# A change to a kernel

A Trainium2 kernel in Tile. Each change is traced through the code before it is run; then its result is given, and at the end why.

## The inputs

From the reference program:

~~~python
D_MODEL = 1024
BATCH = 1
SEQ = 512
DEPTH = 2
CHUNK = 64
N_MIXERS = 2
N_LAYERS_A = (DEPTH + 1) // 2
N_LAYERS_B = DEPTH // 2
A_HEADS = 8
A_HEAD_DIM = 64
A_V_DIM = 2 * A_HEAD_DIM
Q_BLOCK = 128
T5_BUCKETS = 32
T5_MAX_DIST = 1024
B_HEADS = 16
B_HEAD_DIM = D_MODEL // B_HEADS
LEFT_CHUNKS = 8
BAND = (LEFT_CHUNKS + 1) * CHUNK
MAX_REL = 256
N_EXPERTS = 16
N_GROUPS = 4
E_PER_GROUP = N_EXPERTS // N_GROUPS
TOPK_GROUPS = 1
TOP_K = 2
D_FF_EXPERT = 512
NORM_EPS = 1e-6
NEG_INF = -1e30
kernel_name = "hybrid_diffattn_chunkattn_grouped_moe"
_drawn_inputs = setup_inputs
def setup_inputs(seed: int = 0) -> dict:
    key = jax.random.key(seed)
    ks = jax.random.split(key, 24)
    D, F, E = D_MODEL, D_FF_EXPERT, N_EXPERTS
    nrm = lambda k, shape, s: jax.random.normal(k, shape, jnp.float32) * s
    gain = lambda k, shape: 1.0 + 0.02 * jax.random.normal(k, shape, jnp.float32)
    return {
        "x": nrm(ks[0], (BATCH, SEQ, D), 1.0),
        "c": nrm(ks[1], (BATCH, D), 1.0),
        "ada_w": nrm(ks[2], (DEPTH, D, 6 * D), 0.5 * D ** -0.5),
        "ada_b": nrm(ks[3], (DEPTH, 6 * D), 0.01),
        "norm_mix_g": gain(ks[4], (DEPTH, D)),
        "norm_ffn_g": gain(ks[5], (DEPTH, D)),
        "t5_bias": nrm(ks[6], (T5_BUCKETS, A_HEADS), 0.2),
        "a_w_qkv": nrm(ks[7], (N_LAYERS_A, D, 3 * D), D ** -0.5),
        "a_q_gain": gain(ks[8], (N_LAYERS_A, A_HEAD_DIM)),
        "a_k_gain": gain(ks[9], (N_LAYERS_A, A_HEAD_DIM)),
        "a_lambda": nrm(ks[10], (N_LAYERS_A, 4, A_HEAD_DIM), 0.1),
        "a_subln_g": gain(ks[11], (N_LAYERS_A, A_V_DIM)),
        "a_w_o": nrm(ks[12], (N_LAYERS_A, D, D), D ** -0.5),
        "b_w_qkv": nrm(ks[13], (N_LAYERS_B, D, 3 * D), D ** -0.5),
        "b_q_gain": gain(ks[14], (N_LAYERS_B, B_HEAD_DIM)),
        "b_k_gain": gain(ks[15], (N_LAYERS_B, B_HEAD_DIM)),
        "b_rel_bias": nrm(ks[16], (N_LAYERS_B, B_HEADS, 2 * MAX_REL + 1), 0.2),
        "b_w_o": nrm(ks[17], (N_LAYERS_B, D, D), D ** -0.5),
        "router_w": nrm(ks[18], (D, E), D ** -0.5),
        "router_bias": nrm(ks[19], (E,), 0.01),
        "moe_w_gate": nrm(ks[20], (DEPTH, E, D, F), D ** -0.5),
        "moe_w_up": nrm(ks[21], (DEPTH, E, D, F), D ** -0.5),
        "moe_w_down": nrm(ks[22], (DEPTH, E, F, D), F ** -0.5),
    }
def setup_inputs(seed=0):
    import zlib
    import numpy as np
    out = dict(_drawn_inputs(seed))
    spreads = {}
    factors = {'norm_mix_g': 4.612,
     'a_q_gain': 7.605,
     'a_k_gain': 5.93,
     'a_subln_g': 3.519,
     'b_q_gain': 8.0,
     'b_k_gain': 8.0,
     'b_rel_bias': 4.97}
    for name, (base, spread) in spreads.items():
        noise = np.random.default_rng([zlib.crc32(name.encode()), seed]).standard_normal(out[name].shape)
        drawn = base * np.exp(spread * noise) if base else spread * noise
        out[name] = __import__('jax').numpy.asarray(drawn.astype(out[name].dtype))
    for name, factor in factors.items():
        out[name] = (out[name] * factor).astype(out[name].dtype)
    return out
~~~

## The kernel

This version passes the check below. Parts that the changes do not touch are left out, as marked.

~~~python
import math
from contextlib import ExitStack
from itertools import islice
import numpy as np
import concourse.bass as bass
import concourse.tile as tile
from concourse import mybir
from concourse._compat import with_exitstack
F32 = mybir.dt.float32
F32R = mybir.dt.float32r
BF = mybir.dt.bfloat16
F16 = mybir.dt.float16
I32 = mybir.dt.int32
AF = mybir.ActivationFunctionType
OP = mybir.AluOpType
AX = mybir.AxisListType
PSUM = bass.MemoryType.PSUM
DRAM = bass.MemoryType.DRAM
D = 1024
S = 512
NT = S // 128
NE = 16
FF = 512
# ... lines 24 to 29 stand in the diff
        self.nc, self.pool, self.tag, self.bufs = nc, pool, tag, bufs
        self.todo, self.ready, self.live = [], [], []
    def add(self, items):
        self.todo.extend(items)
        self.pump()
# ... lines 35 to 40 stand in the diff
                self.nc.sync.dma_start(s.rearrange("p (a b) -> p a b", b=a.shape[-1]), a)
            self.ready.append(t)
            self.live.append([t, False])
    def take(self):
        return self.ready.pop(0)
    def done(self, t):
        for v in self.live:
            if v[0] is t:
                v[1] = True
        while self.live and self.live[0][1]:
            self.live.pop(0)
        self.pump()
def run_streams(streams):
    live = [[g, float(tot), 0.0] for g, tot in streams]
    while live:
        s = min(live, key=lambda v: v[2] / v[1])
# ... lines 57 to 61 left out
def trunk_kernel(
# ... lines 63 to 67 left out
    router_w, router_bias, moe_w_gate, moe_w_up, moe_w_down,
    t5_onehot, out,
):
    nc = tc.nc
    V, A, P, G = nc.vector, nc.scalar, nc.tensor, nc.gpsimd
    ctx.enter_context(tc.manual_schedule())
    const = ctx.enter_context(tc.tile_pool(name="const", bufs=1))
    small = ctx.enter_context(tc.tile_pool(name="small", bufs=3))
    dram = ctx.enter_context(tc.tile_pool(name="dram", bufs=1, space=DRAM))
    ringp = ctx.enter_context(tc.tile_pool(name="ring", bufs=1))
    psum = ctx.enter_context(tc.tile_pool(name="psum", bufs=1, space=PSUM))
    def bank(tag, bufs):
        return psum.tile([128, 512], F32, tag=tag, name=tag, bufs=bufs)
    def bc_row(ap, off, n):
        return bass.AP(tensor=ap.tensor, offset=ap.offset + off, ap=[[0, 128], [1, n]])
    def col(ap, off, p, n=1):
        return bass.AP(tensor=ap.tensor, offset=ap.offset + off, ap=[[n, p], [1, n]])
    def flip(b):
        v = b.rearrange("p (t i) -> p t i", i=128)
        return bass.AP(tensor=v.tensor, offset=v.offset + 127, ap=[list(v.ap[0]), list(v.ap[1]), [-1, 128]])
    bg, fin_bg = [], []
    def bg_step(n=1, q=None):
        for _ in range(n):
# ... lines 91 to 112 left out
        G.tensor_scalar(m, src, scale, eps, op0=OP.mult, op1=OP.add)
        G.tensor_scalar(y.bitcast(I32), m.bitcast(I32), -0.5, float(0x5F3759DF), op0=OP.mult, op1=OP.add)
        for _ in range(3):
# ... lines 116 to 120 left out
    def rsqrt(n, src, scale, eps, later=None, out=None):
# ... lines 122 to 145 left out
    V.tensor_scalar(cth, cth, 1.0, None, op0=OP.add)
    V.reciprocal(cth, cth)
    V.tensor_mul(csil, ccol, cth)
    R_A = 3
    ring = Ring(nc, ringp, "ring", R_A)
# ... lines 151 to 162 left out
    BLOCKS = []
# ... lines 164 to 178 left out
    def mixer_items(l):
        items = []
# ... lines 181 to 186 left out
    ring.add([ada_item0(0, i) for i in range(4)] + [w_item(0, BLOCKS[0])] + [ada_item0(1, i) for i in range(4)]
             + mixer_items(0))
# ... lines 189 to 191 left out
    ssq = const.tile([128, NT, 2], F32)
    def square(t, nb, sq):
        A.activation(sq, xs[:, t, 512 * nb:512 * nb + 512], AF.Square, accum_out=ssq[:, t, nb:nb + 1])
    for t in range(NT):
        for nb in range(2):
            square(t, nb, bank("s", 2))
    jp = const.tile([128, 128], I32)
    G.iota(jp, pattern=[[1, 128]], base=0, channel_multiplier=-1)
    ident = const.tile([128, 128], F32)
    V.tensor_scalar(ident, jp, 0.0, None, op0=OP.is_equal)
    before = const.tile([128, 128], F16)
    V.tensor_scalar(before, jp, 0.0, None, op0=OP.is_gt)
    ones_b = const.tile([128, 128], F16)
    V.memset(ones_b, 1.0)
    ones_f = const.tile([128, 1], F32)
    V.memset(ones_f, 1.0)
    slot1 = const.tile([128, 128], BF)
    G.iota(slot1, pattern=[[1, 128]], base=1, channel_multiplier=0,
           allow_small_or_imprecise_dtypes=True)
    lower = const.tile([128, 4, 4], F32)
    V.memset(lower, 0.0)
    for e in range(1, 4):
        V.memset(lower[:, e, 0:e], 1.0)
    aux = const.tile([128, NT, NE, 5], BF)
    G.iota(aux[:, :, :, 0], pattern=[[128, NT], [0, NE]], base=-int(OOB), channel_multiplier=0,
# ... lines 217 to 222 stand in the diff
    G.dma_start(rb, bc_row(router_bias, 0, NE))
    gmix = const.tile([128, 2, 8], F32)
    gffn = const.tile([128, 2, 8], F32)
    for l in range(2):
        for o, g in ((gmix, norm_mix_g), (gffn, norm_ffn_g)):
            G.dma_start(o[:, l, :].rearrange("p (h j) -> p h j", j=4),
                        bass.AP(tensor=g.tensor, offset=g.offset + l * D, ap=[[4, 128], [512, 2], [1, 4]]))
    qg = const.tile([128, 2, 2], F32)
    for l, (a, b) in enumerate(((a_q_gain, a_k_gain), (b_q_gain, b_k_gain))):
        for h in range(2):
            G.dma_start(qg[64 * h:64 * h + 64, l, 0:1], col(a, 0, 64))
            G.dma_start(qg[64 * h:64 * h + 64, l, 1:2], col(b, 0, 64))
    gain = const.tile([128, 2, 1], F32)
    lambda_init = 0.8 - 0.6 * math.exp(0.0)
    subg = const.tile([128, 128], F32)
    G.dma_start(subg, bc_row(a_subln_g, 0, 128))
    lam2 = const.tile([128, 4], F32)
    nlam = const.tile([128, 1], F32)
    def gains(rws, lamb, lpr):
        V.tensor_copy(rw[:, :, :NE], rws)
        V.scalar_tensor_tensor(gain, qg[:, :, 0:1], 0.125, qg[:, :, 1:2], op0=OP.mult, op1=OP.mult)
        V.tensor_scalar(subg, subg, 1.0 - lambda_init, None, op0=OP.mult)
        V.tensor_mul(lpr[:, 0, :], lamb[:, 0, :], lamb[:, 1, :])
        V.tensor_mul(lpr[:, 1, :], lamb[:, 2, :], lamb[:, 3, :])
        V.tensor_reduce(lam2[:, 0:2], lpr, axis=AX.X, op=OP.add)
# ... lines 248 to 254 left out
    def split_half(raw, k, scale=None, eng=V):
# ... lines 256 to 293 left out
    def ada_first(h, i):
        raw = ring.take()
# ... lines 296 to 315 left out
    def ada_sum(l, g, v, w, last):
        first = 0 not in mod_ps
# ... lines 318 to 355 left out
        at = (((1, 2), (0, 0)), ((2, 2),), ((3, 0),))[g]
# ... lines 357 to 362 left out
    def first_parts(eng=G):
        raw = ring.take()
        parts = [split_half(raw, k, eng=eng) for k in range(2)]
        ring.done(raw)
        return parts
    def mixer(l, on_half, on_x, before_tail, tail_side, first):
        stk, st = ExitStack(), ExitStack()
        attk = stk.enter_context(tc.tile_pool(name="attk", bufs=1))
        att = st.enter_context(tc.tile_pool(name="att", bufs=1))
# ... lines 372 to 376 left out
        htp = hst.enter_context(tc.tile_pool(name="htp", bufs=1, side="right"))
# ... lines 378 to 388 left out
        if l == 0:
# ... lines 390 to 397 left out
            raw = ring.take()
            first = [split_half(raw, 0, eng=V)]
            cols_first(0)
        state = {}
        def load_split(i):
            raws, parts = [], []
            def piece(k):
                if k == 0:
                    raws.append(ring.take())
                raw = raws[0]
# ... lines 408 to 488 left out
                t = att.tile([128, 512], F32, tag="T", name="T", bufs=2 + 2 * l)
# ... lines 490 to 494 left out
        def post_qk(i, q, raw):
# ... lines 496 to 499 left out
            bg.append(lambda: V.tensor_reduce(ss, sq.rearrange("p t (h d) -> p (t h) d", d=64),
                                              axis=AX.X, op=OP.add))
# ... lines 502 to 505 left out
        def main_block(n):
            kind, i, q = BLOCKS[n]
            parts, _ = state["cur"]
# ... lines 509 to 511 left out
            side = []
# ... lines 513 to 515 left out
            if not nxt:
                side = list(tail_side)
# ... lines 518 to 529 left out
            if kind == "qkv":
                raw = (att if i == 2 else htp).tile([128, NT, 256], F32, tag="v" if i == 2 else "big", name="raw",
# ... lines 532 to 579 left out
        def flush_post():
# ... lines 581 to 583 left out
            i, q, raw = state.pop("post")
# ... lines 585 to 606 left out
        def att_stream(q):
# ... lines 608 to 610 left out
            def scores(pr, qt):
# ... lines 612 to 622 left out
                for m in range(2):
                    T = Tt[2 * q + pr, 0 if l == 0 else m]
# ... lines 625 to 682 left out
                on = att.tile([128, 4, 128], F32, tag="on", name="on", bufs=1)
# ... lines 684 to 735 left out
        idx = {b: n for n, b in enumerate(BLOCKS)}
        groups = []
        for q in range(4):
            groups.append([idx["qkv", i, q] for i in range(3)])
        groups.append([idx["wo", 0, q] for q in range(3)])
# ... lines 741 to 743 left out
        for n, ns in enumerate(groups):
# ... lines 745 to 747 left out
            if 1 <= n <= 4:
                streams.append((att_stream(n - 1), att_cost()))
            if n == 3:
                while ada_tot:
                    ada_tot.pop()()
                while pe_bg:
                    pe_bg.pop(0)()
                state["g1"] = att.tile([128, D], F32, tag="g1", name="g1", bufs=1)
                G.dma_start(state["g1"], bc_row(modd, l * 6 * D + 2 * D, D))
            run_streams(streams)
            for _ in main:
                pass
            flush_post()
            if n == 4:
                state["finish_b"](*state.pop("fin"))
            if n == 3:
                hst.close()
# ... lines 765 to 789 stand in the diff
        hs = dram.tile([S, D], F32, name=f"hs{l}")
        xb = dram.tile([S, D], F32, name=f"xb{l}")
        srw = small.tile([128, NE], F32, tag="srw", name="srw", bufs=2)
        rstd = small.tile([128, NT], F32, tag="rstd", name="rstd", bufs=2)
        T = {}
        def before_tail():
            T["ring"] = Ring(nc, mst.enter_context(tc.tile_pool(name="mring", bufs=1, side="right")), "mring", R_M)
            T["ss"] = small.tile([128, NT, 2], F32, tag="ssx", name="ssx")
            ring.add([a for _, a, w in items if w == 0])
            T["ring"].add([a for _, a, w in items if w == 1])
# ... lines 800 to 823 stand in the diff
            T["rwa"] = p.tile([128, 8, 32], F32, name="rwa")
            V.tensor_mul(T["rwa"], rw, mcol[:, l, 3, :, None].to_broadcast([128, 8, 32]))
            m = p.tile([128, NE, 8], F32, name="rwm")
            V.tensor_mul(m.rearrange("p e j -> p j e"), rw[:, :, 0:NE], mcol[:, l, 2, :, None].to_broadcast([128, 8, NE]))
            V.tensor_reduce(srw, m, axis=AX.X, op=OP.add)
            T["lg"] = bank("o", 1)
        def on_half(t, nb, ps):
            A.activation(ps, xs[:, t, 512 * nb:512 * nb + 512], AF.Square, accum_out=T["ss"][:, t, nb:nb + 1])
        def on_cols(t, k):
            if k == 0:
                T["hT"] = T["p"].tile([128, 8, 128], F32, name="hTr", tag="hTr", bufs=1)
            b = bank("tr", 2)
            for j in range(4):
                P.transpose(b[:, 128 * j:128 * j + 128], xs[:, t, 512 * k + j:512 * k + 512:4], ident)
            if t == NT - 1:
                A.activation(T["hT"][:, 4 * k:4 * k + 4, :], b, AF.Copy)
            else:
                V.tensor_copy(T["hT"][:, 4 * k:4 * k + 4, :], b)
        def on_row(t):
            last = t == NT - 1
            for o in rsqrt1(T["ss"][:, t, 0:1], T["ss"][:, t, 1:2], rstd[:, t:t + 1], V if last else G):
                o()
            h = T["p"].tile([128, D], F32, tag="h", name="h", bufs=3)
# ... lines 847 to 861 left out
        def on_x(t, nb):
            if t + nb == 0:
                on_start()
            elif nb:
# ... lines 866 to 868 left out
                T["keep"] = lambda: nc.sync.dma_start(xb[128 * t:128 * t + 128, :], xs[:, t, :])
                if t < NT - 1:
                    T.pop("keep")()
# ... lines 872 to 874 left out
            if t == NT:
                on_router(NT - 1)
                T["lsb"] = T["p"].tile([128, 128], F32, name="lsb")
                A.activation(T["lsb"], T["lg"][:, 0:128], AF.Copy)
                late.pop(0)()
        ast, tail = mixer(l, on_half, on_x, before_tail, 2 * [lambda: split_next(G)], first)
        T["ring2"] = Ring(nc, rst.enter_context(tc.tile_pool(name="mring2", bufs=1, side="right")), "mring2", R_N)
        T["ring2"].add([a for _, a, w in items if w == 2])
        T["p"] = tp.enter_context(tc.tile_pool(name="trans", bufs=1, side="right"))
        for _ in tail:
            pass
        lgb = bank("tr", 2)
        P.transpose(lgb[:, 0:128], T["lsb"], ident)
        sc = small.tile([128, NT, NE], F32, tag="sc", name="sc", bufs=1)
        E4 = [128, NT, NE]
        V.tensor_tensor(sc, lgb[:, 0:128].rearrange("p (t e) -> p t e", e=32)[:, :, :NE],
                        rstd[:, :, None].to_broadcast(E4), op=OP.mult)
        V.tensor_tensor(sc, sc, srw[:, None, :].to_broadcast(E4), op=OP.add)
        A.activation(sc, sc, AF.Exp, scale=-1.0)
# ... lines 894 to 902 stand in the diff
        tmp = sst.enter_context(tc.tile_pool(name="tmp", bufs=1))
        V.tensor_scalar(sc, sc, 1.0, None, op0=OP.add)
        V.reciprocal(sc, sc)
        sel = tmp.tile(E4, F32, name="sel")
        V.tensor_tensor(sel, sc, rb[:, None, :].to_broadcast(E4), op=OP.add)
        s4 = sel.rearrange("p t (g e) -> p (t g) e", e=4)
        def beats(src, n):
            sh = [128, n, 4, 4]
            d = tmp.tile(sh, F32, name=f"d{n}")
            eq = tmp.tile(sh, F32, name=f"eq{n}")
            i0, i1 = src[:, :, None, :].to_broadcast(sh), src[:, :, :, None].to_broadcast(sh)
            rk = rt.tile([128, n, 4], F32, name=f"rk{n}")
            return rk, [
                lambda: V.tensor_tensor(d, i0, i1, op=OP.subtract),
                lambda: V.scalar_tensor_tensor(eq, d, 0.0, lower[:, None, :, :].to_broadcast(sh),
                                               op0=OP.is_equal, op1=OP.mult),
                lambda: V.scalar_tensor_tensor(eq, d, 0.0, eq, op0=OP.is_gt, op1=OP.add),
                lambda: V.tensor_reduce(rk, eq, axis=AX.X, op=OP.add)]
# ... lines 921 to 928 left out
        V.tensor_reduce(gs.rearrange("p t g -> p (t g)"), pr6, axis=AX.X, op=OP.max)
# ... lines 930 to 934 left out
        rk_ops[3]()
        rkg_ops[3]()
        top = tmp.tile([128, 16, 4], F32, name="top")
        V.tensor_scalar(top, rk, 2.0, None, op0=OP.is_lt)
        rg_b = rkg.rearrange("p t g -> p (t g)")[:, :, None].to_broadcast([128, 16, 4])
        Mb = rt.tile(E4, F16, name="Mb")
        V.scalar_tensor_tensor(Mb.rearrange("p t (g e) -> p (t g) e", e=4), rg_b, 0.0, top,
                               op0=OP.is_equal, op1=OP.mult)
        b = bank("tr", 2)
        P.matmul(b[:, 0:64], before, Mb.rearrange("p t e -> p (t e)"), start=True, stop=False)
        for t in range(NT - 1):
            P.matmul(b[:, NE * (t + 1):64].rearrange("p (t e) -> p t e", e=NE), ones_b,
                     Mb[:, t:t + 1, :].to_broadcast([128, NT - 1 - t, NE]), start=False, stop=(t == NT - 2))
# ... lines 948 to 960 stand in the diff
                c = slice(0 if i is not None else 1, 4 if w is not None else 1)
                P.matmul(b[:, c], rows[:, t, :], a[:, t, c], start=(t == 0), stop=(t == NT - 1 and i is None))
                if i is not None:
                    P.matmul(b[:, 0:1], rows[:, t, :], a[:, t, 4:5], start=False, stop=(t == NT - 1))
            if i is not None:
# ... lines 966 to 973 stand in the diff
            G.memset(t, 0.0)
        def gather(e):
# ... lines 976 to 984 stand in the diff
        sst.close()
        mp = mst.enter_context(tc.tile_pool(name="moe", bufs=1))
# ... lines 987 to 1014 stand in the diff
                P.transpose(b[:, 128 * t:128 * t + 128], oneh[-e][:, t, :], ident)
            spread[e] = mp.tile([128, NT, 128], F32R, tag=f"spread{e - PAIR[0]}", name="spread")
            A.activation(spread[e], b, AF.Copy)
        hgT, gps, ups, he, heT = {}, {}, {}, {}, {}
        def turned(src, k):
            b = bank("tr", 2)
            for j in range(4):
                P.transpose(b[:, 128 * j:128 * j + 128], src[:, 512 * k + j:512 * k + 512:4], ident)
            return b
        def t_row(b, i, f):
            A.activation(f, b[:, 128 * (i % 4):128 * (i % 4) + 128], AF.Identity,
                         scale=mcol[:, l, 3, i:i + 1], bias=mcol[:, l, 2, i:i + 1])
        def t_parts(src, step=4):
            hi = mp.tile([128, 8, 128], F32R, tag="hgTh", name="hgTh")
            lo = mp.tile([128, 8, 128], F32R, tag="hgTl", name="hgTl")
            for k in range(2):
                b = turned(src, k)
                f = mp.tile([128, 4, 128], F32, tag="hgTf", name="hgTf")
                for j in range(0, 4, step):
                    r, s = slice(j, j + step), slice(4 * k + j, 4 * k + j + step)
                    for i in range(j, j + step):
                        t_row(b, 4 * k + i, f[:, i, :])
# ... lines 1037 to 1042 stand in the diff
            return d
# ... lines 1044 to 1051 stand in the diff
                    w = slice(512 * j, 512 * j + 512)
                    three(b, lhs[0][:, 2 * k + j, :], lhs[1][:, 2 * k + j, :], wh[:, w], wl[:, w],
# ... lines 1054 to 1061 stand in the diff
        def act2(t, u, pool):
            V.scalar_tensor_tensor(t, t, 0.5, u, op0=OP.mult, op1=OP.mult)
            return t
        def evac_y(w, banks, y):
            for nb in range(2):
                s = slice(512 * nb, 512 * nb + 512)
# ... lines 1068 to 1097 stand in the diff
                            slot_sums(oho, ax4, ixo, wso)
                            G.indirect_dma_start(out=hgo, out_offset=None, in_=hs,
                                                 in_offset=bass.IndirectOffsetOnAxis(ap=ixo, axis=0),
                                                 bounds_check=S - 1, oob_is_err=False)
                            for k in range(2):
                                b = turned(hgo, k)
                                for i in range(4 * k, 4 * k + 4):
                                    t_row(b, i, hTo[:, i, :])
                            gb, ub = bank("mm", 2), bank("s", 2)
# ... lines 1107 to 1113 stand in the diff
                                for nb in range(2):
                                    P.matmul(ob[nb], heTo[:, j, :], piece(2, j, nb), start=(j == 0), stop=(j == 3))
                            scatter(ixo, evac_y(wso, ob, yo))
        def load_rows():
            for t in range(NT):
                nc.sync.dma_start(xs[:, t, :], xb[128 * t:128 * t + 128, :])
        TILES = [(t, nb) for nb in range(2) for t in range(NT)]
        ysplit, cb = {}, {}
        def split_y(e, banks):
            y = mp.tile([128, D], F32, tag="y", name="y", bufs=2)
            hi = wsp.tile([128, D], F32R, tag="whi", name="whi")
            lo = wsp.tile([128, D], F32R, tag="wlo", name="wlo")
            for nb in range(2):
                s = slice(512 * nb, 512 * nb + 512)
                V.scalar_tensor_tensor(y[:, s], banks[nb], wsl[:, e:e + 1], g2[:, s], op0=OP.mult, op1=OP.mult)
                A.activation(hi[:, s], y[:, s], AF.Copy)
                V.tensor_sub(lo[:, s], y[:, s], hi[:, s].bitcast(F32))
            ysplit[e] = (hi, lo)
        def combine(e, tiles):
            for c in tiles:
                t, nb = c
                if e == PAIR[0]:
                    n = TILES.index(c) // 2
                    cb[c] = bank(("mm", "s", "tr", "o" if c == TILES[6] else "ada")[n], 2 if n < 3 else 1)
                for k in range(2):
                    P.matmul(cb[c], spread[e][:, t, :], ysplit[e][k][:, 512 * nb:512 * nb + 512],
                             start=(e == PAIR[0] and k == 0), stop=(e == PAIR[1] and k == 1))
# ... lines 1141 to 1147 stand in the diff
            if e in (5, 7):
# ... lines 1149 to 1155 stand in the diff
            gather(e)
# ... lines 1157 to 1196 stand in the diff
                w = slice(512 * nb, 512 * nb + 512)
# ... lines 1198 to 1217 stand in the diff
            combine(PAIR[1], [c])
            t, nb = c
            s = slice(512 * nb, 512 * nb + 512)
            V.tensor_add(xs[:, t, s], xs[:, t, s], cb.pop(c))
            if l == 0:
                square(t, nb, mp.tile([128, 512], F32, tag="th", name="sq", bufs=2))
            else:
                nc.sync.dma_start(out.rearrange("b (t p) d -> p (b t) d", p=128)[:, t, s], xs[:, t, s])
        first = first_parts() if l == 0 else None
        rst.close()
        mst.close()
def _t5_onehot():
    rel = np.arange(RELW) - S
    nb, mx = 16, 8
    n = np.abs(rel)
    nf = np.maximum(n, 1).astype(np.float32)
    large = mx + (np.log(nf / np.float32(mx)) / np.float32(math.log(1024 / mx)) * np.float32(nb - mx)).astype(np.int32)
    b = np.where(rel > 0, nb, 0) + np.where(n < mx, n, np.minimum(large, nb - 1))
    return (np.arange(32)[:, None] == b[None, :]).astype(np.float32)
_INS = ["x", "c", "ada_w", "ada_b", "norm_mix_g", "norm_ffn_g", "t5_bias",
        "a_w_qkv", "a_q_gain", "a_k_gain", "a_lambda", "a_subln_g", "a_w_o",
        "b_w_qkv", "b_q_gain", "b_k_gain", "b_rel_bias", "b_w_o",
        "router_w", "router_bias", "moe_w_gate", "moe_w_up", "moe_w_down"]
_OUTS = [((1, S, D), "float32")]
def kernel(**inputs):
# ... lines 1243 to 1249 left out
    for name in _INS + ["t5_onehot"]:
        a = np.ascontiguousarray(ins[name])
        arrays[f"in_{name}_dram"] = a
        args.append(nc.dram_tensor(f"in_{name}_dram", a.shape, mybir.dt.from_np(a.dtype),
                                   kind="ExternalInput").ap())
    for i, (shape, dtype) in enumerate(_OUTS):
        args.append(nc.dram_tensor(f"out_{i}_dram", shape, mybir.dt.from_np(np.dtype(dtype)),
# ... lines 1257 to 1261 left out
~~~

## The check

Each version is built for the chip and then run in the instruction-level simulator with its race detector on. The run must end, and the outputs must be finite and agree with the reference within bounds. A version can fail by a data race, a semaphore race, a deadlock, NaN or inf, wrong values, a read of memory that it has not written, or a refusal by the build. The simulator fills memory that was never written with NaN and refuses most reads of bytes that still belong to an earlier tile. Tile gives a tile its slot at its first write; tiles of one tag take their slots in the order in which the code first writes them, while other ready work may be reordered; a deadlock over slots is found when the kernel is built. The race detector takes semaphore waits and drains, with what follows from them, as order. Queue order serves between TensorE's matmuls and transposes, except in the row-tile case below; on another engine it does not order a compute instruction's write after an earlier compute instruction's read, whatever the distance. It also counts as data races, when nothing orders them, two engines on one PSUM bank and 32-partition quadrant, reads included; two matmuls from different row tiles of one tiling mode into one bank and quadrant; and two Pool instructions in which different Q7 cores both read or both write the same 16 partitions, the cores being counted from each operand's start partition. A wait on an engine's compute instruction covers its earlier compute instructions. Most reads of SBUF or PSUM bytes last written under another tensor's name are refused, padding included.

## Change 1, to the kernel above

~~~diff
--- before.py
+++ after.py
@@ -24,6 +24,10 @@
 EPS = 1e-6
 NEG = -1e30
 RELW = 640
+NS = 3
+NP = 3
+NL = NE - NS - 2 * NP
+NR = NE - NS
 OOB = 1024.0
 class Ring:
     def __init__(self, nc, pool, tag, bufs):
@@ -35,6 +39,8 @@
     def pump(self):
         while len(self.live) < self.bufs and self.todo:
             ap = self.todo.pop(0)
+            if callable(ap):
+                ap = ap()
             t = self.pool.tile([128, 2048], F32, tag=self.tag, name=self.tag, bufs=self.bufs)
             for i, a in enumerate(ap):
                 s = t[:, 2048 // len(ap) * i:2048 // len(ap) * (i + 1)]
@@ -217,6 +223,14 @@
            allow_small_or_imprecise_dtypes=True)
     G.iota(aux[:, :, :, 4], pattern=[[0, NT], [0, NE]], base=0, channel_multiplier=1,
            allow_small_or_imprecise_dtypes=True)
+    seq = const.tile([128, NE], F32)
+    G.iota(seq, pattern=[[1, NE]], base=0, channel_multiplier=0, allow_small_or_imprecise_dtypes=True)
+    room = const.tile([128, NE], F32)
+    V.memset(room, 128.0)
+    V.memset(room[:, NE - 2 * NP:NE], 64.0)
+    upper = const.tile([128, 1], F32)
+    V.memset(upper, OOB)
+    V.memset(upper[0:64], 2 * OOB)
     rw = const.tile([128, 8, 32], F32)
     V.memset(rw, 0.0)
     rb = const.tile([128, NE], F32)
@@ -765,25 +779,27 @@
                 before_tail()
         st.close()
         return stk, main_stream([idx["wo", 0, 3]])
-    def weights_items(l):
-        def gu(w, e, h):
-            return [bass.AP(tensor=w.tensor, offset=w.offset + (l * NE + e) * D * FF + h * 512 * FF,
-                            ap=[[4 * FF, 128], [FF, 4], [1, FF]])]
-        def dn(e, h):
-            return [bass.AP(tensor=moe_w_down.tensor,
-                            offset=moe_w_down.offset + (l * NE + e) * D * FF + h * 2 * D,
-                            ap=[[4 * D, 128], [D, 2], [1, D]])]
+    UNITS = [(v,) for v in range(NS)] + [(NS + NL + i, NE - 1 - i) for i in range(NP)] + [(NS + i,) for i in range(NL)]
+    NU = len(UNITS)
+    def n_split(u):
+        return 1 if len(UNITS[u]) == 1 and (u + 1 == NU or len(UNITS[u + 1]) == 1) else 0
+    def weights_items(l, expert):
+        def src(w, v):
+            return w[l, v:v + 1] if v < NS else w[l, bass.ds(expert(v), 1)]
+        def gu(w, v, h):
+            return lambda: [src(w, v).rearrange("o (h p j) f -> p (o h) j f", p=128, j=4)[:, h]]
+        def dn(v, h):
+            return lambda: [src(moe_w_down, v).rearrange("o (p h d) f -> p (o h) d f", p=128, h=2)[:, h]]
         it = []
-        for e in range(NE + 1):
-            if e < NE:
-                it += [("gu", gu(w, e, h)) for w in (moe_w_gate, moe_w_up) for h in range(2)]
-            if e:
-                it += [("gu" if e < 17 else "dn", dn(e - 1, 0)), ("dn", dn(e - 1, 1))]
-        slot = []
-        for i in range(len(it)):
-            slot.append((slot[-1] + 1) % (R_A + R_M + R_N + R_3) if slot else 0)
-        return [(k, a, 0 if i < R_A else 1 if i < R_A + R_M else 2 if i < R_A + R_M + R_N else 3) for (k, a), i in zip(it, slot)]
-    R_M, R_N, R_3 = 5, 4, 0
+        for u in range(NU + 1):
+            if u < NU:
+                k = "gu" if len(UNITS[u]) == 1 else "raw"
+                it += [(k, gu(w, v, h)) for w in (moe_w_gate, moe_w_up) for h in range(2) for v in UNITS[u]]
+            if u:
+                it += [("gu" if h < n_split(u - 1) else "dn", dn(v, h)) for h in range(2) for v in UNITS[u - 1]]
+        n = R_A + R_M + R_N
+        return [(k, a, 0 if i % n < R_A else 1 if i % n < R_A + R_M else 2) for i, (k, a) in enumerate(it)]
+    R_M, R_N = 5, 4
     first = None
     for l in range(2):
         tp, mst, rst = (ExitStack() for _ in range(3))
@@ -800,24 +816,36 @@
             if l == 0:
                 ring.add([w_item(1, BLOCKS[0])] + mixer_items(1))
         split_q, down_q, open_ = [], [], []
-        items = weights_items(l)
+        ids, rows_of = {}, {}
+        def expert(v):
+            if v not in rows_of:
+                rows_of[v] = nc.values_load(ids["t"][0:1, v:v + 1], engines=[mybir.EngineType.SP], min_val=0, max_val=NE - 1)
+            return rows_of[v]
+        items = weights_items(l, expert)
         pieces = list(items)
         def ring_of(w):
-            return (ring, T["ring"], T.get("ring2"), T.get("ring3"))[w]
+            return (ring, T["ring"], T.get("ring2"))[w]
+        def pass_on():
+            while pieces and pieces[0][0] == "dn":
+                r = ring_of(pieces.pop(0)[2])
+                down_q.append((r, r.take()))
         def split_next(eng=V):
             if open_:
                 r, raw = open_.pop()
                 split_q.append(split_half(raw, 1, eng=eng))
                 r.done(raw)
                 return
-            while pieces and pieces[0][0] == "dn":
-                r = ring_of(pieces.pop(0)[2])
-                down_q.append((r, r.take()))
-            if pieces:
+            pass_on()
+            if pieces and pieces[0][0] == "gu":
                 r = ring_of(pieces.pop(0)[2])
                 raw = r.take()
                 split_q.append(split_half(raw, 0, eng=eng))
                 open_.append((r, raw))
+        def raw_next():
+            pass_on()
+            k, _, w = pieces.pop(0)
+            assert k == "raw"
+            return ring_of(w), ring_of(w).take()
         late = []
         def on_start():
             p = T["p"]
@@ -894,9 +922,6 @@
         bg_step(len(late), late)
         tp.close()
         ast.close()
-        if R_3:
-            T["ring3"] = Ring(nc, rst.enter_context(tc.tile_pool(name="mring3", bufs=1, side="right")), "mring3", R_3)
-            T["ring3"].add([a for _, a, w in items if w == 3])
         rt = mst.enter_context(tc.tile_pool(name="route", bufs=1))
         g2 = rt.tile([128, D], F32, name="g2")
         sst = ExitStack()
@@ -948,13 +973,19 @@
         posm = rt.tile(E4, F32, name="posm")
         V.scalar_tensor_tensor(posm, b[:, 0:64].rearrange("p (t e) -> p t e", e=NE), 1.0, Mb,
                                op0=OP.add, op1=OP.mult)
-        idx = rt.tile([128, NE], I32, name="idx")
-        wsl = rt.tile([128, NE], F32, name="wsl")
+        idx = rt.tile([128, NU], I32, name="idx")
+        idx2 = rt.tile([128, NP], I32, name="idx2")
+        wsl = rt.tile([128, NU], F32, name="wsl")
         oneh = {}
-        def slot_rows(e):
-            o = oneh[e] = rt.tile([128, NT, 128], BF, tag="oneh", name="oneh", bufs=5)
+        def slot_rows(u, dt=BF):
+            if dt == BF:
+                o = oneh[u] = rt.tile([128, NT, 128], BF, tag="oneh", name="oneh", bufs=5)
+            else:
+                o = oneh[-u] = mp.tile([128, NT, 128], F32, tag="oneh32", name="oneh32")
+            n = 128 // len(UNITS[u])
             for t in range(NT):
-                V.tensor_scalar(o[:, t, :], slot1, posm[:, t, e:e + 1], None, op0=OP.is_equal)
+                for h, v in enumerate(UNITS[u]):
+                    V.tensor_scalar(o[:, t, n * h:n * h + n], slot1[:, 0:n], posm[:, t, v:v + 1], None, op0=OP.is_equal)
         def slot_sums(rows, a, i, w):
             b = bank("tr", 2)
             for t in range(NT):
@@ -966,8 +997,23 @@
                 V.tensor_scalar(i, b[:, 0:1], OOB, None, op0=OP.add)
             if w is not None:
                 V.tensor_reduce(w, b[:, 1:4], axis=AX.X, op=OP.add)
-        def slots(e, i=True, w=True):
-            slot_sums(oneh[e], aux[:, :, e, :], idx[:, e:e + 1] if i else None, wsl[:, e:e + 1] if w else None)
+        def slots(u, i=True, w=True):
+            if len(UNITS[u]) == 1:
+                v = UNITS[u][0]
+                slot_sums(oneh[u], aux[:, :, v, :], idx[:, u:u + 1] if i else None, wsl[:, u:u + 1] if w else None)
+                return
+            b = bank("tr", 2)
+            for t in range(NT):
+                P.matmul(b[:, 0:1], oneh[u][:, t, :], aux[:, t, 0, 0:1], start=(t == 0), stop=False)
+                P.matmul(b[:, 0:1], oneh[u][:, t, :], aux[:, t, 0, 4:5], start=False, stop=(t == NT - 1))
+            V.tensor_scalar(idx[:, u:u + 1], b[:, 0:1], OOB, None, op0=OP.add)
+            V.tensor_scalar(idx2[:, u - NS:u - NS + 1], b[:, 0:1], upper, None, op0=OP.add)
+            b = bank("tr", 2)
+            for t in range(NT):
+                for h, v in enumerate(UNITS[u]):
+                    P.matmul(b[64 * h:64 * h + 64, 0:3], oneh[u][:, t, 64 * h:64 * h + 64], aux[:, t, v, 1:4],
+                             start=(t == 0), stop=(t == NT - 1))
+            V.tensor_reduce(wsl[:, u:u + 1], b[:, 0:3], axis=AX.X, op=OP.add)
         HG = 3
         hgs = [rt.tile([128, D], F32, tag="hg", name="hg", bufs=HG) for i in range(HG)]
         for t in hgs:
@@ -976,9 +1022,9 @@
             G.indirect_dma_start(out=hgs[e % HG], out_offset=None, in_=hs,
                                  in_offset=bass.IndirectOffsetOnAxis(ap=idx[:, e:e + 1], axis=0),
                                  bounds_check=S - 1, oob_is_err=False)
-        def scatter(ix, y):
-            G.indirect_dma_start(out=xb, out_offset=bass.IndirectOffsetOnAxis(ap=ix, axis=0), in_=y, in_offset=None,
-                                 bounds_check=S - 1, oob_is_err=False, compute_op=OP.add)
+        def scatter(ix, y, n=128):
+            G.indirect_dma_start(out=xb, out_offset=bass.IndirectOffsetOnAxis(ap=ix[0:n], axis=0), in_=y[0:n],
+                                 in_offset=None, bounds_check=S - 1, oob_is_err=False, compute_op=OP.add)
         slot_rows(0)
         slots(0, w=False)
         gather(0)
@@ -987,28 +1033,48 @@
         b2 = bank("tr", 2)
         for t in range(NT):
             P.matmul(b2[:, 0:NE], ones_b, Mb[:, t, :], start=(t == 0), stop=(t == NT - 1))
-        cmax = rt.tile([128, 1], F32, name="cmax")
-        V.tensor_reduce(cmax, b2[:, 0:NE], axis=AX.X, op=OP.max)
+        cnt = rt.tile([128, NE], F32, name="cnt")
+        key = rt.tile([128, NE], F32, name="key")
+        perm = rt.tile([128, NR, NR], F32, name="perm")
+        place = rt.tile([128, NR], F32, name="place")
         flag = rt.tile([1, 1], I32, name="flag")
-        V.tensor_copy(flag, cmax[0:1, :])
+        ids["t"] = rt.tile([1, NE], I32, name="ids")
         gw = rt.tile(E4, F32, name="gw")
         gsum = rt.tile([128, NT], F32, name="gsum")
+        def moved(src, n):
+            s = mp.tile([128, n, NR, NR], F32, tag="y", name="moved", bufs=2)
+            sh = [128, n, NR, NR]
+            V.tensor_tensor(s, src[:, :, None, :].to_broadcast(sh), perm[:, None, :, :].to_broadcast(sh), op=OP.mult)
+            V.tensor_reduce(src, s, axis=AX.X, op=OP.add)
+        def order_experts():
+            V.tensor_copy(cnt, b2[:, 0:NE])
+            V.scalar_tensor_tensor(key, cnt, -float(NE), seq, op0=OP.mult, op1=OP.add)
+            sh = [128, NR, NR]
+            k = key[:, NS:]
+            V.tensor_tensor(perm, k[:, None, :].to_broadcast(sh), k[:, :, None].to_broadcast(sh), op=OP.is_lt)
+            V.tensor_reduce(place, perm, axis=AX.X, op=OP.add)
+            V.tensor_tensor(perm, seq[:, 0:NR, None].to_broadcast(sh), place[:, None, :].to_broadcast(sh), op=OP.is_equal)
+            V.tensor_copy(key, seq)
+            moved(key[:, None, NS:], 1)
+            V.tensor_copy(ids["t"], key[0:1, :])
+            moved(posm[:, :, NS:], NT)
+            moved(gw[:, :, NS:], NT)
+            moved(cnt[:, None, NS:], 1)
+            V.tensor_sub(cnt, cnt, room)
+            V.tensor_reduce(place[:, 0:1], cnt, axis=AX.X, op=OP.max)
+            V.tensor_copy(flag, place[0:1, 0:1])
         def gate_weights():
             V.tensor_mul(gw, sc, Mb)
             V.tensor_reduce(gsum, gw, axis=AX.X, op=OP.add)
             V.reciprocal(gsum, gsum)
             V.tensor_tensor(gw, gw, gsum[:, :, None].to_broadcast(E4), op=OP.mult)
+            order_experts()
             for i in range(1, 4):
                 G.tensor_copy(aux[:, :, :, i], gw)
                 if i < 3:
                     G.tensor_sub(gw, gw, aux[:, :, :, i])
-        gate_weights()
-        PAIR = (NE - 2, NE - 1)
+        PAIR = (NU - 2, NU - 1)
         spread = {}
-        def pair_rows(e):
-            o = oneh[-e] = mp.tile([128, NT, 128], F32, tag="oneh32", name="oneh32")
-            for t in range(NT):
-                V.tensor_scalar(o[:, t, :], slot1, posm[:, t, e:e + 1], None, op0=OP.is_equal)
         def pair_cols(e):
             b = bank("tr", 2)
             for t in range(NT):
@@ -1037,6 +1103,16 @@
                     A.activation(hi[:, s, :], f[:, r, :], AF.Copy)
                     V.tensor_sub(lo[:, s, :], f[:, r, :], hi[:, s, :].bitcast(F32))
             return hi, lo
+        def t_whole(src):
+            f = mp.tile([128, 8, 128], F32, tag="hgTh", name="hgTw")
+            for k in range(2):
+                b = turned(src, k)
+                for j in range(4):
+                    t_row(b, 4 * k + j, f[:, 4 * k + j, :])
+            return f
+        def t_unit(u):
+            src = hgs[u % HG]
+            return t_parts(src) if len(UNITS[u]) == 1 else t_whole(src)
         def t_mid(src, pool):
             d = pool.tile([128, 4, 128], F32, tag="heT", name="heT")
             A.activation(d, turned(src, 0), AF.Copy)
@@ -1044,8 +1120,23 @@
         def three(o, lh, ll, wh, wl, first, last):
             for i, (a, b) in enumerate(((lh, wh), (ll, wh), (lh, wl))):
                 P.matmul(o, a, b, start=(first and i == 0), stop=(last and i == 2))
+        def pair(b, lhs, w, first, last):
+            for h in range(2):
+                s = slice(64 * h, 64 * h + 64)
+                P.matmul(b[s, :], lhs[:, s], w[h], start=first, stop=last)
         def half(lhs, tag):
             b = bank(tag, 2)
+            if not isinstance(lhs, tuple):
+                for k in range(2):
+                    ws = [raw_next() for _ in range(2)]
+                    for j in range(4):
+                        pair(b, lhs[:, 4 * k + j, :], [w[:, 512 * j:512 * j + 512] for _, w in ws],
+                             k == 0 and j == 0, k == 1 and j == 3)
+                    for r, w in ws:
+                        r.done(w)
+                return b
+            while len(split_q) < 2:
+                split_next()
             for k in range(4):
                 wh, wl = split_q.pop(0)
                 for j in range(2):
@@ -1054,8 +1145,8 @@
                           k == 0 and j == 0, k == 3 and j == 1)
                 split_next()
             return b
-        def act1(g, pool):
-            t = pool.tile([128, FF], F32, tag="th", name="th", bufs=2)
+        def act1(g, pool, tag="th", bufs=2):
+            t = pool.tile([128, FF], F32, tag=tag, name="th", bufs=bufs)
             A.activation(t, g, AF.Tanh, scale=0.5)
             V.scalar_tensor_tensor(t, t, 1.0, g, op0=OP.add, op1=OP.mult)
             return t
@@ -1068,30 +1159,35 @@
                 V.scalar_tensor_tensor(y[:, s], banks[nb], w, g2[:, s], op0=OP.mult, op1=OP.mult)
             return y
         def overflow():
-            cv = nc.values_load(flag[0:1, 0:1], min_val=0, max_val=S)
-            with tc.If(cv > 128):
+            cv = nc.values_load(flag[0:1, 0:1], min_val=-128, max_val=S)
+            with tc.If(cv > 0):
                 with tc.tile_pool(name="ovf", bufs=1) as op_:
                     pe4 = op_.tile([128, NT], F32, name="pe4")
+                    rm = op_.tile([128, 1], F32, name="rm")
                     ax4 = op_.tile([128, NT, 5], BF, name="ax4")
                     ps4 = op_.tile([128, NT], F32, name="ps4")
                     ixo = op_.tile([128, 1], I32, name="ixo")
                     wso = op_.tile([128, 1], F32, name="wso")
                     oho = mp.tile([128, NT, 128], BF, tag="heTh", name="oho")
                     hgo = mp.tile([128, D], F32, tag="y", name="hgo", bufs=2)
-                    yo = mp.tile([128, D], F32, tag="hgTl", name="yo")
+                    yo = mp.tile([128, D], F32, tag="y", name="yo", bufs=2)
                     hTo = yo.rearrange("p (j i) -> p j i", i=128)
                     wbuf = [mp.tile([128, 512], F32, tag=f"spread{i}", name="wbuf") for i in range(2)]
                     G.memset(hgo, 0.0)
                     with tc.For_i(0, NE, 1) as ev:
                         V.tensor_copy(pe4, posm[:, :, bass.ds(ev, 1)])
+                        V.tensor_copy(rm, room[:, bass.ds(ev, 1)])
+                        V.tensor_scalar(pe4, pe4, rm, None, op0=OP.subtract)
                         V.tensor_copy(ax4, aux[:, :, bass.ds(ev, 1), :])
-                        wsrc = [w[l, bass.ds(ev, 1)].rearrange("o (h p j) f -> p (o h) j f", p=128, j=4)
+                        xv = nc.values_load(ids["t"][0:1, bass.ds(ev, 1)], engines=[mybir.EngineType.SP],
+                                            min_val=0, max_val=NE - 1)
+                        wsrc = [w[l, bass.ds(xv, 1)].rearrange("o (h p j) f -> p (o h) j f", p=128, j=4)
                                 for w in (moe_w_gate, moe_w_up, moe_w_down)]
                         def piece(i, j, nb):
                             w = wbuf[(j + nb) % 2]
                             nc.sync.dma_start(w, wsrc[i][:, j // 4, j % 4, 512 * nb:512 * nb + 512])
                             return w
-                        for s in range(1, NT):
+                        for s in range(NT):
                             V.tensor_scalar(ps4, pe4, -128.0 * s, None, op0=OP.add)
                             for t in range(NT):
                                 V.tensor_scalar(oho[:, t, :], slot1, ps4[:, t:t + 1], None, op0=OP.is_equal)
@@ -1107,7 +1203,7 @@
                             for i, bb in enumerate((gb, ub)):
                                 for j in range(8):
                                     P.matmul(bb, hTo[:, j, :], piece(i, j, 0), start=(j == 0), stop=(j == 7))
-                            heo = act2(act1(gb, mp), ub, mp)
+                            heo = act2(act1(gb, mp, "hgTf", 1), ub, mp)
                             heTo = t_mid(heo, mp)
                             ob = [bank("o", 1), bank("ada", 1)]
                             for j in range(4):
@@ -1141,7 +1237,7 @@
         def next_slots(e):
             if e + HG < PAIR[0]:
                 slots(e + HG)
-            if e + HG < NE:
+            if e + HG < NU:
                 gather(e + HG)
             if e in (4, 6):
                 slots(PAIR[e // 2 - 2])
@@ -1149,7 +1245,6 @@
                 pair_cols(PAIR[e // 2 - 2])
         T.pop("keep")()
         G.dma_start(g2, bc_row(modd, l * 6 * D + 5 * D, D))
-        overflow()
         for e in range(1, HG):
             slot_rows(e)
             slots(e, w=False)
@@ -1157,40 +1252,45 @@
         split_next()
         split_next()
         hgT[0] = t_parts(hgs[0], 2)
-        for e in range(NE + 1):
+        gate_weights()
+        for e in range(NU + 1):
+            if e == NS + 1:
+                overflow()
             if e + HG < PAIR[0]:
                 slot_rows(e + HG)
             if e in (4, 6):
                 slot_rows(PAIR[e // 2 - 2])
             if e in (5, 7):
-                pair_rows(PAIR[e // 2 - 2])
-            if e < NE:
+                slot_rows(PAIR[e // 2 - 2], F32)
+            if e < NU:
                 g = half(hgT[e], "mm")
                 th = act1(g, mp)
             if e:
                 f = t_mid(he.pop(e - 1), mp)
                 heT[e - 1] = [f]
-                if e < 17:
+                if n_split(e - 1):
                     hi = mp.tile([128, 2, 128], F32R, tag="heTh", name="heTh")
                     lo = mp.tile([128, 2, 128], F32R, tag="heTl", name="heTl")
                     A.activation(hi, f[:, 0:2, :], AF.Copy)
                     V.tensor_sub(lo, f[:, 0:2, :], hi.bitcast(F32))
                     heT[e - 1] += [hi, lo]
-            if e < NE:
+            if e < NU:
                 u = half(hgT[e], "s")
                 he[e] = act2(th, u, mp)
-            if e + 1 < NE:
-                hgT[e + 1] = t_parts(hgs[(e + 1) % HG])
+            if e + 1 < NU:
+                hgT[e + 1] = t_unit(e + 1)
             if 0 < e <= HG:
                 slots(e - 1, i=False)
             if not e:
                 next_slots(e)
                 continue
-            if e == NE:
+            if e == NU:
                 combine(PAIR[0], TILES[:6])
+            pass_on()
+            two = len(UNITS[e - 1]) == 2
             hT_ = heT.pop(e - 1)
-            raws = [down_q.pop(0) for _ in range(1 if e < 17 else 2)]
-            parts = [] if e >= 17 else [split_q.pop(0) for _ in range(2)]
+            raws = [down_q.pop(0) for _ in range(4 if two else 2 - n_split(e - 1))]
+            parts = [split_q.pop(0) for _ in range(2 * n_split(e - 1))]
             yb2 = []
             for nb in range(2):
                 b = bank("o" if nb == 0 else "ada", 1)
@@ -1198,20 +1298,28 @@
                 for j, (wh, wl) in enumerate(parts):
                     three(b, hT_[1][:, j, :], hT_[2][:, j, :], wh[:, w], wl[:, w], j == 0, False)
                 for j in range(len(parts), 4):
-                    wd = raws[j // 2 - len(raws)][1][:, D * (j % 2):D * (j % 2) + D]
-                    P.matmul(b, hT_[0][:, j, :], wd[:, w], start=(j == 0), stop=(j == 3))
+                    c = slice(D * (j % 2) + 512 * nb, D * (j % 2) + 512 * nb + 512)
+                    if two:
+                        pair(b, hT_[0][:, j, :], [v[:, c] for _, v in raws[2 * (j // 2):2 * (j // 2) + 2]], j == 0, j == 3)
+                    else:
+                        P.matmul(b, hT_[0][:, j, :], raws[j // 2 - len(raws)][1][:, c], start=(j == 0), stop=(j == 3))
                 yb2.append(b)
             for r, wd in raws:
                 r.done(wd)
-            for _ in parts:
+            while len(split_q) < 4 and (open_ or pieces and pieces[0][0] != "raw"):
                 split_next()
             next_slots(e)
             if e - 1 in PAIR:
                 split_y(e - 1, yb2)
             else:
                 y = mp.tile([128, D], F32, tag="y", name="y", bufs=2)
-                scatter(idx[:, e - 1:e], evac_y(wsl[:, e - 1:e], yb2, y))
-            if e == NE - 2:
+                evac_y(wsl[:, e - 1:e], yb2, y)
+                if two:
+                    scatter(idx[:, e - 1:e], y, 64)
+                    scatter(idx2[:, e - 1 - NS:e - NS], y)
+                else:
+                    scatter(idx[:, e - 1:e], y)
+            if e == NU - 2:
                 load_rows()
         combine(PAIR[0], TILES[6:])
         for c in TILES:
~~~

### Trace

1. Hunks in order.
 - Constants: NS=3, NP=3, NL=7, NR=13.
 - `Ring.pump` calls an item that is callable.
 - New const tiles `seq`, `room`, `upper`.
 - `weights_items`: units, lazy APs, rings 3+5+4, tags unchanged.
 - `expert`, `pass_on`, `raw_next`: SP register loads of `ids`; R_3 goes.
 - `idx` has NU columns, `idx2` is new; `slot_rows` and `slots` take units (tag "oneh", bank "tr").
 - `scatter` gets n.
 - `order_experts` and `moved` (tag "y") permute `posm`, `gw`, `cnt`.
 - `t_whole` (tag "hgTh"), `pair`, `half`.
 - `overflow`: tags "y" and "hgTf", `rm`, runtime `xv`.
 - Main loop over NU, with `overflow()` at e=4 and `gate_weights()` later.

2. Units. `UNITS` is (0),(1),(2),(10,15),(11,14),(12,13),(3)...(9), so NU=13 and PAIR=(11,12). `n_split` is 1,1,0,0,0,0, then 1 for units 6 to 12. `idx2[:, u-NS]` runs over 0..2, inside NP=3.

3. APs. "o (h p j) f" gives row h*512+4p+j, as the old offset `h * 512 * FF` with step `4*FF` did. The slice `[:, h]` is [128,4,512], which fills the 2048 columns. "o (p h d) f" gives 4p+2h+d, again the old layout, as [128,2,1024].

4. Does a ring ever come up empty at `take`? Items: u0 0-3; u1 4-7, dn 8,9; u2 10-13, dn 14,15; u3 raw 16-23, dn 24,25; u4 26-33, dn 34-37; u5 38-45, dn 46-49; u6 50-53, dn 54-57; u7 58-61. Item i arrives when i-12 is done.
 Take four halves queued at the start (part of the earlier splitting is left out). e=0 splits 2 to 5. e=1 consumes 4 to 7, splits 6, 7, 8, 10, takes 9 and then splits 11. e=2 splits 12, 13, 14, takes 15, and stops at raw 16 with an empty `split_q`.
 e=3 takes 16-23 (4-11 are done), then 24, 25 (12, 13 done). e=4 takes 26-33 (14-21) and 34-37 (22-25). e=5 takes 38-45 (26-33) and 46-49 (34-37), then the `while` splits 50, 51.
 e=6 splits 52, 53, takes 54-57 (42-45), and splits 58, 59 (46, 47 done at e=5). From e=7 the pattern is that of e=1. At e=12 the explicit `pass_on()` takes the final dn, and the loop ends with `pieces` empty. At e=13 one raw and two parts remain. Counts close.

5. Is `ids` written before an SP load of it? Items 0 to 15 have v<3 and are static. The first dynamic one, 16 (v=10), is built by `done` of item 4. With four halves pre-split that is in e=0, after `gate_weights()`. Its `V.tensor_copy(ids["t"], key[0:1, :])` precedes it and Tile adds the wait.

6. Permutation. `perm[a,b] = k[b] < k[a]`, and its sum is the rank in descending count; keys `seq-16*cnt` are distinct and exact. The second `perm[r,a] = (r == place[a])`, so `moved` yields src at rank r. `key` becomes 3..15, within min/max of the load. `posm`, `gw` and `cnt` move alike. `moved` for NT is 4*169*4=2704 bytes, below the 4096 of "y". Its three free dims match those `beats` already uses.

7. Are unpermuted values read? Before `gate_weights`, `slot_rows(0..2)` read only columns 0..2, which `[:, :, NS:]` leaves alone, and `slots(e, w=False)` reads aux columns 0 and 4, not the later 1..3. `slots(0..2, i=False)` come at e=1..3, after aux is filled.

8. Does `b2` survive? It is a "tr" bank, and `V.tensor_copy(cnt, b2[:, 0:NE])` now runs after `slots(1)`, `slots(2)` and two `turned` banks of the same tag with 2 slots. A strictly rotating allocator would stall `slots(2)` on `b2`. Tile takes slots from a free pool, so the other bank serves those tiles in succession, each read out before the next. This holds, with some residual doubt, because the allocator's own code is not printed.

9. Pair slots. Occupied sum is token-1024, so idx=token. In partitions 0-63 `upper` is 2048, so idx2=token+1024 is skipped by `bounds_check=S - 1`; empty slots give 1024 or 2048. `scatter(idx, y, 64)` covers the low half, `idx2` the high half. One token can be in both, but both write xb and Tile orders them.

10. PSUM. `pair` writes b[0:64] and b[64:128] with K=128: two column tiles, one row tile. The Trainium skill's PSUM page says a first_mm clears bits over the bank in only the quadrants written, so interleaved groups in quadrants 0-1 and 2-3 are independent. The weight sums `b[64 * h:64 * h + 64, 0:3]` are the same case.

11. Tags. `t_whole` is 4096 bytes in "hgTh", as `hi` is; the previous unit's last read is in `half(..., "s")` just before. "oneh" has five slots: by unit 5 at e=2 unit 0's is free, last read by `slots(0, i=False)` at e=1, and so is unit 3's, last read by `slots(3)` at e=0; by unit 6 at e=3 unit 1's is free, read at e=2. `slot_rows(11)` at e=4 finds a slot free too.

12. `overflow` at e=4. hgT[4] holds "hgTh", he[3] holds one "th". The block uses neither: `act1(gb, mp, "hgTf", 1)`, two "y" slots, "heTh", and spread0/1, whose real tiles come at e=5 and e=7. heT[2] is already popped. Banks "o" and "ada" were read out at e=3. Slot arithmetic: posm-room-128s, s from 0, covers 65.. for pairs and 129.. for singles; unselected zeros go negative and match nothing. Flag lies between -128 and 448, inside the declared bounds. No ring pump happens inside the If, so cached `rows_of` values are defined outside it.

13. End: `load_rows` at e=11 follows the scatter of unit 10; units 11 and 12 go through `combine`. gather(12) at e=9 follows slots(12) at e=6. New rt space is near 1 KB; the whole total is not printed.

14. Forecast: a pass. The riskiest new access is the late read of `b2`, closed by free-pool slots, with every other "tr" tile read out in between; a build deadlock there, or a space or register refusal, is the remaining risk.

Verdict before the run: it passes the check (chance of passing: 73 in 100).

### Result

The version passed the check. It also gave the right result on a Trainium2 chip.

## Why change 1 passed

A near version deadlocked:

~~~text
DeadlockException: Deadlock detected!
Tile th_5064 (needed by I-4951, BassTileConditionalBlock from kernel.py::1158) is waiting for a slot of tag 'th' (without tag= or offset=, a tile's tag is its name) of pool 'moe' (bufs=2); only 1 of that tag's slots is held (by th_4842), but this control-flow block can't start until as many are free as its body uses.
If the tiles on a line above must be live at the same time, raise bufs= for their tag or give some of them another tag.
  line 1356, in kernel: with _tile.TileContext(nc) as tc:
~~~

From that version to this one (the hunks that bear on the fault; 5 others are left out):

~~~diff
--- before.py
+++ after.py
@@ -1141,6 +1146,6 @@
                 split_next()
             return b
-        def act1(g, pool):
-            t = pool.tile([128, FF], F32, tag="th", name="th", bufs=2)
+        def act1(g, pool, tag="th", bufs=2):
+            t = pool.tile([128, FF], F32, tag=tag, name="th", bufs=bufs)
             A.activation(t, g, AF.Tanh, scale=0.5)
             V.scalar_tensor_tensor(t, t, 1.0, g, op0=OP.add, op1=OP.mult)
@@ -1199,5 +1204,5 @@
                                 for j in range(8):
                                     P.matmul(bb, hTo[:, j, :], piece(i, j, 0), start=(j == 0), stop=(j == 7))
-                            heo = act2(act1(gb, mp), ub, mp)
+                            heo = act2(act1(gb, mp, "hgTf", 1), ub, mp)
                             heTo = t_mid(heo, mp)
                             ob = [bank("o", 1), bank("ada", 1)]
~~~

The place most easily broken is `overflow()` at `e == NS + 1`. It now runs inside the main loop, while `he[3]`, the "th" tile made by `act1(g, mp)` at e=3, is unread until `t_mid(he.pop(e - 1), mp)` at e=4, after the block.

The near version called `act1(gb, mp)` inside the `tc.If`, taking "th" with two slots. The loop `for s in range(NT)`, as printed in this version, makes four such tiles, so the body uses both slots. The message states the rule: the block cannot start until as many slots are free as its body uses. It names one held slot, th_4842, which is likely `he[3]`. That tile's reader follows the block, so the cycle is closed and the build stops.

Here the call is `act2(act1(gb, mp, "hgTf", 1), ub, mp)`. The slot is the right size: [128, 512] and `t_parts`' [128, 4, 128] are both 2048 bytes. It is also free at e=4: units 3 and 4 go through `t_whole`, which uses no "hgTf", and the last `t_parts` before it was for unit 2, at e=1.

The other tags in the body are free as well: unit 1's "heTh" was last read at e=2, the "y" tiles have readers issued before the block, and the real "spread" tiles come later.

The trace in hindsight. Step 12 decided it: it names the live "th" tile and quotes the "hgTf" call that avoids it. It does not state the message's rule that a control-flow block needs its body's slots free beforehand. Step 14 ranks the late read of `b2` as riskier, yet the near version broke at the tag step 12 had cleared.

Step 8 rested on a guess about slot choice among the "tr" banks; the clean build settles that no deadlock arises there. Step 4 assumed four pre-split halves from partly left-out code, and step 13 had no full space total; the pass settles that no ring came up empty and that the space sufficed in this version.

To carry over. When a conditional block is moved into a loop, list each tag its body allocates, count the slots it uses, and check that no tile read only after the block still holds one of them.
